# A change to a kernel

A Trainium2 kernel in raw Bass for eight cores. Each change is traced through the code before it is run; then its result is given, and at the end why.

## The inputs

From the reference program:

~~~python
D_MODEL = 2048
BATCH = 1
SEQ = 512
DEPTH = 1
N_HEADS_A = 8
HEAD_DIM_A = 128
D_A = N_HEADS_A * HEAD_DIM_A
MOBA_BLOCK = 256
MOBA_TOPK = 3
Q_CHUNK = 32
N_BUCKETS = 32
MAX_DISTANCE = 128
N_HEADS_B = 8
QK_DIM_B = 128
V_DIM_B = 128
D_B_QK = N_HEADS_B * QK_DIM_B
D_B = N_HEADS_B * V_DIM_B
RET_CHUNK = 128
ROT_BASE = 10000.0
D_PLE = 256
EPS = 1e-6
SPLIT_SIZES = (D_A, D_A, D_A, D_A, D_B_QK, D_B_QK, D_B, D_B, D_MODEL, D_MODEL)
D_IN = sum(SPLIT_SIZES)
kernel_name = 'hybrid_moba_retention_gated_block'
_drawn_inputs = setup_inputs
def setup_inputs(seed: int = 0) -> dict:
    key = jax.random.key(seed)
    ks = jax.random.split(key, 13)
    f32 = jnp.float32
    nrm = lambda k, shape, s: jax.random.normal(k, shape, f32) * s
    return {
        'x': nrm(ks[0], (BATCH, SEQ, D_MODEL), 1.0),
        'p': nrm(ks[1], (DEPTH, BATCH, SEQ, D_PLE), 1.0),
        'g_mix': 1.0 + nrm(ks[2], (DEPTH, D_MODEL), 0.02),
        'w_in': nrm(ks[3], (DEPTH, D_MODEL, D_IN), D_MODEL ** -0.5),
        'w_a': nrm(ks[4], (DEPTH, D_A, D_MODEL), D_A ** -0.5),
        'w_b': nrm(ks[5], (DEPTH, D_B, D_MODEL), D_B ** -0.5),
        'w_out': nrm(ks[6], (DEPTH, D_MODEL, D_MODEL), D_MODEL ** -0.5),
        'g_ple': 1.0 + nrm(ks[7], (DEPTH, D_MODEL), 0.02),
        'w_ple_gate': nrm(ks[8], (DEPTH, D_MODEL, D_MODEL), D_MODEL ** -0.5),
        'w_ple_proj': nrm(ks[9], (DEPTH, D_PLE, D_MODEL), D_PLE ** -0.5),
        'rel_bias': nrm(ks[10], (N_BUCKETS, N_HEADS_A), 0.5),
        'g_final': 1.0 + nrm(ks[11], (D_MODEL,), 0.02),
    }
def setup_inputs(seed=0):
    import zlib
    import numpy as np
    out = dict(_drawn_inputs(seed))
    spreads = {}
    factors = {'g_mix': 4.705, 'g_ple': 8.0, 'rel_bias': 3.112, 'g_final': 2.905}
    for name, (base, spread) in spreads.items():
        noise = np.random.default_rng([zlib.crc32(name.encode()), seed]).standard_normal(out[name].shape)
        drawn = base * np.exp(spread * noise) if base else spread * noise
        out[name] = __import__('jax').numpy.asarray(drawn.astype(out[name].dtype))
    for name, factor in factors.items():
        out[name] = (out[name] * factor).astype(out[name].dtype)
    return out
~~~

## The kernel

This version passes the check below. Parts that the changes do not touch are left out, as marked.

~~~python
from contextlib import ExitStack
import numpy as np
import concourse.bass as bass
from concourse import mybir
CORES = 8
P = 128
S, D = 512, 2048
NH, DH = 8, 128
D_A = NH * DH
D_PLE = 256
EPS = 1e-6
BUCKETS, MAX_DISTANCE = 32, 128
BLOCK = 256
ROT_BASE = 10000.0
MASK = -1.0e30
BIG = 1.0e38
KT = D // P
TT = S // P
OWN = S // CORES
PER = OWN // TT
CH = 512
STEP = 2 * CH
PAIRS = NH // 2
CHUNKS = KT // 2
REV = S + PER
WIDTH = [(TT - kt) * P for kt in range(TT)]
SEEN = [sum(WIDTH[:kt]) for kt in range(TT + 1)]
F32, F32R = mybir.dt.float32, mybir.dt.float32r
ACT = mybir.ActivationFunctionType
ALU = mybir.AluOpType
AX = mybir.AxisListType
COPY = ACT.Copy
SCALE = float(DH) ** -0.5
UNITS = [("q_b", "h", KT), ("q_a", "h", KT), ("z_b", "h", KT), ("z_a", "h", KT), ("g_b0", "h", KT), ("g_b1", "h", KT),
         ("g_a0", "h", KT), ("g_a1", "h", KT), ("ple0", "p", 2), ("ple1", "p", 2), ("b0", "y_b", NH), ("b1", "y_b", NH),
         ("a0", "y_a", NH), ("a1", "y_a", NH), ("out0", "m", KT), ("out1", "m", KT), ("gate0", "x1", KT),
         ("gate1", "x1", KT)]
UNIT = {name: i for i, (name, *_) in enumerate(UNITS)}
ACC = {"q_b": 4, "q_a": 5, "z_b": 4, "z_a": 5, "g_b0": 4, "g_b1": 4, "g_a0": 4, "g_a1": 4, "ple0": 4, "ple1": 4, "b0": 4,
       "b1": 5, "a0": 0, "a1": 2, "out0": 4, "out1": 5, "gate0": 0, "gate1": 3}
TURN_BANK, SCORE_BANK, FOLD_BANK, MEAN_BANK = 6, 7, 5, 2
Y_BANK = 7, 1
RING = 9
HIS = 3
CTX_RING = 3
X_SLOTS, EXTRA_SLOTS = 16, 4
LONG = {"own": 0.87, "keys": 5.45, "fold": 0.87, "fold_turn": 0.45, "scores_a": 3.5, "ctx": 1.75, "val": 0.87,
        "unit_turn": 0.45, "scores_b": 0.87, "turn_p": 0.45, "turn_a": 0.4, "x_rms": 1.7, "y_turn": 0.45}
BLOCK_LONG = 1.52
BLOCKS = "own", "keys", "fold", "val", "xT", "xn"
LEAD = 4.0
SPLIT_AHEAD = 4
class Plan:
    def __init__(self):
        self.entries, self.due = [], []
        self.pe, self.dma, self.s = 9.0, 3.0, 0
        self.own = []
        self.hold = False
    def emit(self, kind, *rest):
        if kind in BLOCKS:
            self.entries.append((kind, self.s) + rest)
            self.s += 1
            self.dma += BLOCK_LONG
        else:
            self.entries.append((kind,) + rest)
        self.pe += LONG.get(kind, 0.0)
    def flush(self, everything=False):
        while self.due and (everything or self.due[0][0] <= self.pe):
            self.emit(*self.due.pop(0)[1])
    def job(self, delay, *entry):
        self.due.append((self.pe + delay, entry))
        self.due.sort(key=lambda d: d[0])
    def step(self, kind, *rest):
        self.emit(kind, *rest)
        self.hold = False
        self.flush()
    def split(self, *block):
        at, passed = len(self.entries), 0
        while at and self.entries[at - 1][0] not in ("keys", "x_square", "split") and passed < SPLIT_AHEAD:
            at -= 1
            passed += self.entries[at][0] in BLOCKS
        self.entries.insert(at, ("split",) + block)
    def want(self, *names):
        for name in names:
            self.own += [(UNIT[name], k) for k in range(UNITS[UNIT[name]][2])]
    def own_step(self):
        u, k = self.own.pop(0)
        self.emit("own", u, k)
        self.flush()
        name, _, steps = UNITS[u]
        if k == steps - 1:
            self.hold = True
            self.job(0.1, "unit_out", u)
            if name[:2] == "q_" or name[0] == "a" or name[:3] == "out":
                self.job(1.4, "unit_turn", u)
                self.job(2.0, "unit_in", u)
            if name[:4] == "gate":
                self.job(1.0, "unit_in", u)
    def fill(self, most=99, least=0):
        n = 0
        while self.own and n < most and (n < least or (not self.hold and self.dma + BLOCK_LONG <= self.pe - LEAD)):
            self.own_step()
            n += 1
def make_plan():
    plan = Plan()
    step, job, fill = plan.step, plan.job, plan.fill
    plan.emit("load", "gains")
    plan.want("q_b", "q_a", "z_b", "z_a", "g_b0", "g_b1", "g_a0", "g_a1", "ple0", "ple1")
    for k in range(CHUNKS):
        plan.split("xT", k)
        plan.split("keys", 0, k)
        plan.emit("xT", k)
        step("keys", 0, k)
        plan.emit("x_square", k)
        if k == 0:
            for name in ("x_f", "eyes", "x_tok"):
                plan.emit("load", name)
            plan.dma += 3.0
            job(0.0, "own_scale")
            job(3.0, "own_rms")
        if k == 3:
            plan.emit("load", "bias")
            plan.emit("load", "turn")
            plan.dma += 2.0
            job(0.0, "bias_row")
        if k == 5:
            plan.emit("load", "decay")
            plan.dma += 3.0
        if k:
            fill()
    job(3.0, "x_rms")
    for j in range(4):
        job(0.0, "k_turn", 0, j)
        job(2.0 + 0.1 * j, "k_sum", 0, j)
    fill(least=6)
    plan.flush()
    for k in range(CHUNKS):
        plan.split("keys", 1, k)
        step("keys", 1, k)
        if k == 1:
            for i in range(2):
                at = 7.0 * i + 4.0
                for delay, name in ((0.0, "scores_b"), (1.2, "decay"), (2.4, "turn_b"), (3.4, "p_b")):
                    job(at + delay, name, i)
        if k == 5:
            plan.emit("load", "bias_table")
        fill()
    for j in range(4):
        job(0.0, "k_turn", 1, j)
        job(2.0 + 0.1 * j, "k_sum", 1, j)
    for i in range(2):
        at = 7.0 * i + 10.0
        for delay, name in ((0.0, "scores_b"), (1.2, "decay"), (2.4, "turn_b"), (3.4, "p_b")):
            job(at + delay, name, 2 + i)
    def context(n):
        step("ctx", n)
        plan.emit("ctx_out", n)
    def turn(c, g):
        plan.emit("fold_turn", c, g)
        plan.emit("fold_in", c, g)
    def fold(c, g):
        step("fold", c, g)
        plan.emit("fold_out", c, g)
    values = []
    def value():
        if values:
            step("val", values.pop(0))
    def scores(c):
        plan.emit("xn", c)
        step("scores_a", c)
        plan.emit("split", "xn", c)
    d = 0
    for c in range(CHUNKS):
        fold(c, 0)
        fill(most=1, least=1)
        value()
        fill(least=1)
        fold(c, 1)
        fill(most=2)
        value()
        fill(least=0 if c else 1)
        turn(c, 0)
        if c >= 4:
            context(d)
            values.append(d)
        if c:
            scores(c - 1)
        else:
            fill(least=1)
        turn(c, 1)
        if c >= 4:
            context(d + 1)
            values.append(d + 1)
            d += 2
    fill(most=1, least=1)
    value()
    fill(least=1)
    value()
    context(d)
    values.append(d)
    scores(CHUNKS - 1)
    for b in range(TT):
        at = 3.2 * b
        for delay, name in ((0.0, "soft"), (2.6, "exp"), (3.4, "norm"), (5.4, "turn_a"), (6.2, "p_a")):
            job(at + delay, name, b)
    context(d + 1)
    values.append(d + 1)
    d += 2
    for d in range(d, 2 * KT, 2):
        fill(most=1, least=1)
        value()
        fill(least=1)
        value()
        if d == KT:
            job(0.3, "y_out", 0)
            job(3.0, "y_turn", 0)
            job(3.6, "y_in", 0)
            plan.flush(everything=True)
        if d == KT + 4:
            plan.want("b0", "b1")
            plan.emit("load", "g_rows")
        fill()
        context(d)
        context(d + 1)
        values += [d, d + 1]
    fill(most=1, least=1)
    value()
    fill(most=1, least=1)
    value()
    job(0.3, "y_out", 1)
    job(1.4, "y_turn", 1)
    job(2.0, "y_in", 1)
    while plan.own:
        plan.own_step()
    plan.flush(everything=True)
    plan.want("a0", "a1")
    while plan.own:
        plan.own_step()
    for name in ("out", "gate"):
        pair = UNIT[name + "0"], UNIT[name + "1"]
        plan.own = [(u, k) for half in range(2) for u in pair for k in range(half * KT // 2, (half + 1) * KT // 2)]
        if name == "gate":
            job(2.5, "x1_rms")
        while plan.own:
            plan.own_step()
    plan.flush(everything=True)
    plan.emit("finish")
    return plan.entries
PLAN = make_plan()
STREAM = [e for e in PLAN if e[0] in BLOCKS]
WEIGHTS = [e for e in STREAM if e[0] not in ("xT", "xn")]
W_OF = {(e[0],) + e[2:]: w for w, e in enumerate(WEIGHTS)}
S_OF = {(e[0],) + e[2:]: e[1] for e in STREAM}
SPLIT_OF = {e[1:]: n for n, e in enumerate(e for e in PLAN if e[0] == "split")}
RING_SLOT = X_SLOTS
HI_SLOT = RING_SLOT + RING
EXTRA_SLOT = HI_SLOT + HIS
SLOTS = EXTRA_SLOT + EXTRA_SLOTS
def share_slots():
    lands, highs = {}, {}
    free = [(RING_SLOT + i, None) for i in range(RING)]
    high = [(HI_SLOT + i, None) for i in range(HIS)]
    queue = list(range(len(STREAM)))
    def give():
        while free and queue:
            lands[queue.pop(0)] = free.pop(0)
    splits_left = 2 * CHUNKS
    for e in PLAN:
        give()
        if e[0] == "split" and S_OF[e[1:]] not in lands:
            raise ValueError(f"{e} comes before a slot for its block")
        if e[0] == "split" and e[1] == "keys":
            highs[S_OF[e[1:]]] = high.pop(0)
            splits_left -= 1
        if e[0] in ("own", "fold", "val", "keys"):
            former = "step", W_OF[(e[0],) + e[2:]]
            free.append((lands[e[1]][0], former))
            if e[0] == "keys":
                (high if len(high) < splits_left else free).append((highs[e[1]][0], former))
        elif e[0] == "split" and e[1] in ("xT", "xn"):
            free.append((lands[S_OF[e[1:]]][0], (e[1], e[2])))
        elif e[0] == "scores_a" and e[1] == CHUNKS - 1:
            free += [(EXTRA_SLOT + i, ("scores_a", e[1])) for i in range(EXTRA_SLOTS)]
        elif e[0] == "ctx" and e[1] >= KT and e[1] % 2:
            i = (e[1] - KT) // 2
            free += [(i, ("ctx", e[1])), (CHUNKS + i, ("ctx", e[1]))]
    give()
    return lands, highs
LANDS, HIGHS = share_slots()
def own_positions(core):
    i, tile = np.arange(OWN) // TT, np.arange(OWN) % TT
    return P * (TT - 1 - tile) + PER * core + PER - 1 - i
def shape_constants(core):
    f = np.float32
    pos = own_positions(core)
    dist = int(pos[0]) - np.arange(REV)
    n = np.maximum(dist, 0)
    exact = BUCKETS // 2
    large = exact + (np.log(np.maximum(n, 1).astype(f) / f(exact)) / f(np.log(MAX_DISTANCE / exact))
                     * f(BUCKETS - exact)).astype(np.int32)
    bucket = np.where(n < exact, n, np.minimum(large, BUCKETS - 1))
    onehot = ((np.arange(BUCKETS)[:, None] == bucket[None]) & (dist >= 0)[None]).astype(f)
    mask = np.broadcast_to(np.where(dist >= 0, f(0), f(MASK)), (NH, REV)).astype(f)
    theta = (f(1) / (f(ROT_BASE) ** np.linspace(0, 1, DH // 2, dtype=f))).astype(f)
    ang = (np.arange(S, dtype=f)[:, None] * theta[None]).astype(f).T
    cos, sin = np.cos(ang).astype(f), np.sin(ang).astype(f)
    cos, sin = np.concatenate([cos, cos]), np.concatenate([-sin, sin])
    gamma = 1.0 - 2.0 ** (-5.0 - np.arange(NH))
    diff = pos[:, None] - np.arange(S)[None, :]
    decay = np.where(diff >= 0, gamma[:, None, None] ** np.maximum(diff, 0), 0.0).astype(f)
    decay = decay.reshape(PAIRS, P, S).transpose(1, 0, 2)
    eye, own = np.eye(P, dtype=f), np.eye(OWN, dtype=f)
    turn = np.stack([cos, sin], axis=1)
    eyes = np.concatenate([eye, np.tile(own, (2, 2))], axis=1)
    return {"c_onehot": onehot, "c_mask": mask, "c_turn": turn, "c_turn_own": np.ascontiguousarray(turn[:, :, pos]),
            "c_decay": np.ascontiguousarray(decay), "c_eyes": eyes}
def hybrid_block(nc, w_stream, x_t, x_n, x_f, x_tok, p_own, gains, g_final, rel_bias, c_onehot, c_mask, c_turn, c_turn_own,
                 c_decay, c_eyes, out):
    bias_row = nc.dram_tensor("bias_row", [NH, REV], F32)
    top = [(nc.sbuf_base + 31) // 32 * 32]
    def place(name, shape, dt=F32):
        offset = top[0]
        top[0] += (4 * int(np.prod(shape[1:])) + 31) // 32 * 32
        assert top[0] <= nc.sbuf_usable_end, (name, top[0], nc.sbuf_usable_end)
        return nc.alloc_sbuf_tensor_at(name, shape, dt, offset=offset), offset
    def overlay(base, size):
        used = [0]
        def put(name, shape, dt=F32):
            offset = base + used[0]
            used[0] += 4 * int(np.prod(shape[1:]))
            assert used[0] <= size, (name, used[0], size)
            return nc.alloc_sbuf_tensor_at(name, shape, dt, offset=offset)
        return put
    KIB = 1024
# ... lines 335 to 342 left out
    over_slots, over_raw = overlay(x_at, 4 * STEP * SLOTS), overlay(x_at, 4 * STEP * SLOTS)
    slots = [over_slots(f"slot{i}", [P, STEP], F32R) for i in range(SLOTS)]
    raw = [over_raw(f"raw{i}", [P, STEP]) for i in range(SLOTS)]
    k_rot, k_at = place("k_rot", [P, 4, S])
# ... lines 347 to 413 left out
    with ExitStack() as ctx:
        bank = [ctx.enter_context(nc.psum_tensor(f"bank{i}", [P, CH], F32)) for i in range(8)]
        key_banks, turn_bank, score_bank, fold_bank = bank[0:4], bank[TURN_BANK], bank[SCORE_BANK], bank[FOLD_BANK]
        moba = bank[0][:, :], bank[1][:, 0:WIDTH[1]], bank[2][:, 0:WIDTH[2]], bank[1][:, WIDTH[1]:CH]
        def sem(name):
            return ctx.enter_context(nc.semaphore(name))
        raw_landed = {slot: sem(f"raw_landed{slot}") for slot in sorted({slot for slot, _ in LANDS.values()})}
        gains_landed, own_landed, row_landed = sem("gains_landed"), sem("own_landed"), sem("row_landed")
        eyes_landed, bias_in_landed, turn_landed = sem("eyes_landed"), sem("bias_in_landed"), sem("turn_landed")
# ... lines 423 to 439 left out
        fold_out_done, fold_turned, qk_hi_ready, qk_lo_ready = (sem("fold_out_done"), sem("fold_turned"), sem("qk_hi_ready"),
                                                                sem("qk_lo_ready"))
        scores_a_done, scaled, gate_summed = sem("scores_a_done"), sem("scaled"), sem("gate_summed")
        gate_finite, cap_ready, biased, max_ready = sem("gate_finite"), sem("cap_ready"), sem("biased"), sem("max_ready")
        exp_done, row_inv_ready, probs_a_ready, p_a_turned = (sem("exp_done"), sem("row_inv_ready"), sem("probs_a_ready"),
                                                              sem("p_a_turned"))
        pA_hi_ready, pA_lo_ready = sem("pA_hi_ready"), sem("pA_lo_ready")
        ctx_done, ctx_ready = sem("ctx_done"), sem("ctx_ready")
        y_squared, y_root, y_inv_ready = sem("y_squared"), sem("y_root"), sem("y_inv_ready")
        y_gated, y_normed, y_turned, y_ready = sem("y_gated"), sem("y_normed"), sem("y_turned"), sem("y_ready")
        b_gated, a_gated, merged_ready, m_ready = sem("b_gated"), sem("a_gated"), sem("merged_ready"), sem("m_ready")
        x1_ready, x1_squared, x1_f_ready = sem("x1_ready"), sem("x1_squared"), sem("x1_f_ready")
        x1_summed, x1_root, inv1_ready, inv1_half_ready = (sem("x1_summed"), sem("x1_root"), sem("inv1_ready"),
                                                           sem("inv1_half_ready"))
        gate_tanh, gate_added, x2_ready, x2_squared, x2_scaled = (sem("gate_tanh"), sem("gate_added"), sem("x2_ready"),
                                                                  sem("x2_squared"), sem("x2_scaled"))
        x2_summed, x2_root, inv2_ready, result_ready = sem("x2_summed"), sem("x2_root"), sem("inv2_ready"), sem("result_ready")
        out_stored = sem("out_stored")
        block = ctx.enter_context(nc.Block())
        def blocks(tile):
            return tile.rearrange("p (b t) -> p b t", t=OWN)
        def tiles(row):
            return row.rearrange("p (j c) -> p j c", c=P)
        def per_token(row):
            return row.unsqueeze(1).broadcast_to([P, NH, OWN])
        def raw_of(s):
            return raw[LANDS[s][0]][:, :]
        def landing(s):
            slot = LANDS[s][0]
            return raw_landed[slot], 16 * sum(LANDS[t][0] == slot for t in range(s + 1))
        def raw_wait(eng, s):
            semaphore, value = landing(s)
            eng.wait_ge(semaphore, value)
        def acc_of(unit):
            return bank[ACC[UNITS[unit][0]]]
        emptied = {"q_b": (nat_ready, 1), "q_a": (nat_ready, 2), "z_b": (z_ready, 1), "z_a": (z_ready, 2),
                   "g_b0": (g_ready, 1), "g_b1": (g_ready, 2), "g_a0": (g_ready, 3), "g_a1": (g_ready, 4),
                   "ple0": (ple_ready, 1), "ple1": (ple_ready, 2), "b0": (b_gated, 1), "b1": (b_gated, 2),
                   "a0": (a_gated, 1), "a1": (a_gated, 2), "out0": (x1_ready, 1), "out1": (x1_ready, 2)}
        def unit_done(eng, unit):
            eng.wait_ge(step_done, W_OF["own", unit, UNITS[unit][2] - 1] + 1)
        def context_bank(n):
            return bank[3 if n % 2 == 0 or n < KT // 2 else FOLD_BANK if n < KT else 0]
        turn_units = [e[1] for e in PLAN if e[0] == "unit_turn"]
        def parts_of(kind, *rest):
            if kind == "xT":
                k = rest[0]
                return [t[:, 2 * k:2 * k + 2, :].rearrange("p k n -> p (k n)") for t in (xT_hi, xT_lo)]
            if kind == "xn":
                k = rest[0]
                return [t[:, 2 * k:2 * k + 2, :, :].rearrange("p k t n -> p (k t n)") for t in (xn_hi, xn_lo)]
            s = S_OF[(kind,) + rest]
            return slots[HIGHS[s][0]][:, :], slots[LANDS[s][0]][:, :]
        def pB_part(weights, kt, pair):
            n = TT - kt
            part = weights[:, SEEN[kt]:SEEN[kt] + n * P].rearrange("p (b h t) -> p h b t", b=n, h=NH)
            return part[:, 2 * pair:2 * pair + 2, :, :]
        def turned_pair(kt):
            n = TT - kt
            part = score_bank[:, kt * P:(kt + 1) * P].rearrange("p (h t b) -> p h b t", h=2, b=TT)
            return part[:, :, 0:n, :]
        turned_fold = turn_bank[:, :].rearrange("p (f n b) -> p f b n", f=2, b=TT)
        def by_block(folded, c, g):
            half = CH // TT // 2
            return folded[:, c % 2, :, :].rearrange("p f (b n) -> p f b n", b=TT)[:, :, :, g * half:(g + 1) * half]
        def pA_part(weights, kt, b):
            return weights[:, SEEN[kt] + b * P:SEEN[kt] + (b + 1) * P]
        @block.sync
        def _(sp):
            def slot_empty(former):
                if former is None:
                    return
                kind, i = former
                if kind == "step":
                    sp.wait_ge(step_done, i + 1)
                elif kind == "scores_a":
                    sp.wait_ge(scores_a_done, i + 1)
                elif kind == "ctx":
                    sp.wait_ge(ctx_done, i + 1)
                else:
                    sp.wait_ge(lo_ready, SPLIT_OF[kind, i] + 1)
                    if kind == "xT":
                        sp.wait_ge(x_squared, i + 1)
            w = 0
            for e in PLAN:
                kind = e[0]
                if kind in BLOCKS:
                    s = e[1]
                    slot_empty(LANDS[s][1])
                    if kind == "xT":
                        src = x_t[e[2]]
                    elif kind == "xn":
                        src = x_n[e[2]]
                    else:
                        src = w_stream[w]
                        w += 1
                    semaphore, _ = landing(s)
                    sp.dma_start(raw_of(s), src).then_inc(semaphore, 16)
                elif kind == "load":
                    what = e[1]
                    if what == "gains":
                        sp.dma_start(g_cols[:, :, :], gains).then_inc(gains_landed, 16)
                    elif what == "x_f":
                        sp.dma_start(h[:, :, :], x_f).then_inc(own_landed, 16)
                    elif what == "eyes":
                        sp.dma_start(eyes[:, :], c_eyes).then_inc(eyes_landed, 16)
                    elif what == "x_tok":
                        sp.dma_start(x_row[:, :, :], x_tok).then_inc(row_landed, 16)
                    elif what == "bias":
                        sp.dma_start(rel_sb[:, :], rel_bias).then_inc(bias_in_landed, 16)
                        sp.dma_start(onehot[:, :], c_onehot).then_inc(bias_in_landed, 16)
                        sp.dma_start(mask_row[:, :], c_mask).then_inc(bias_in_landed, 16)
                        sp.dma_start(p_sb[:, :, :], p_own).then_inc(p_landed, 16)
                    elif what == "turn":
# ... lines 554 to 573 left out
        def _(pool):
            pool.wait_ge(inv_x_ready, 1)
            pool.wait_ge(decay_landed, 16)
            for pair in range(PAIRS):
                for i in range(2):
                    if i:
                        pool.wait_ge(decay_scaled, 2 * pair + 1)
                    pool.tensor_tensor(decay[:, pair, :], decay[:, pair, :], inv_x[:, :], ALU.mult
                                       ).then_inc(decay_scaled, 1)
        @block.tensor
        def _(pe):
            def passes(acc, st_hi, st_lo, mv_hi, mv_lo, first, last):
                pe.matmul(acc, st_hi, mv_hi, start=first, stop=False)
                pe.matmul(acc, st_hi, mv_lo, start=False, stop=False)
                return pe.matmul(acc, st_lo, mv_hi, start=False, stop=last)
            def split_ready(*what):
                pe.wait_ge(hi_ready, SPLIT_OF[what] + 1)
                pe.wait_ge(lo_ready, SPLIT_OF[what] + 1)
            def halves(acc, st, left, right, first, last):
                pe.matmul(acc[0:OWN, :], st, left, start=first, stop=last)
                return pe.matmul(acc[OWN:P, :], st, right, start=first, stop=last)
            def key_bank_empty(n):
                pe.wait_ge(k_cos, n + 1)
                pe.wait_ge(k_swapped, 2 * (n + 1))
            def own_step(s, u, k):
                name, operand, steps = UNITS[u]
                if k == 0:
                    former = [other for other, *_ in UNITS[:u] if ACC[other] == ACC[name]]
                    if former:
                        pe.wait_ge(*emptied[former[-1]])
                    elif name == "q_a":
                        pe.wait_ge(bias_added, 2)
                    if name == "b1":
                        pe.wait_ge(ctx_ready, KT)
                    if name in ("a0", "gate1"):
                        pe.wait_ge(ctx_ready, 2 * KT)
                    if name == "a1":
                        pe.wait_ge(pA_lo_ready, TT)
                    if operand == "h":
                        pe.wait_ge(h_ready, 1)
                    elif operand == "p":
                        pe.wait_ge(p_landed, 16)
                    elif operand in ("y_a", "y_b"):
                        pe.wait_ge(y_ready, 1 if operand == "y_b" else 2)
                if operand == "m" and k in (0, KT // 2):
                    pe.wait_ge(m_ready, 1 if k == 0 else 2)
                if operand == "x1" and k in (0, KT // 2):
                    pe.wait_ge(x1_f_ready, 1 if k == 0 else 2)
                raw_wait(pe, s)
                st = {"h": h, "p": p_sb, "y_a": y_a, "y_b": y_b, "m": m_f, "x1": x1_f}[operand]
                halves(acc_of(u), st[:, k, :], raw_of(s)[:, 0:CH], raw_of(s)[:, CH:], k == 0, k == steps - 1
                       ).then_inc(step_done, 1)
            def keys_step(half, k):
                split_ready("xT", k)
                split_ready("keys", half, k)
                hi, lo = parts_of("keys", half, k)
                for kk in range(2):
                    for j in range(4):
                        if k == 0 and kk == 0 and half:
                            key_bank_empty(j)
                        cols = slice(kk * CH + j * DH, kk * CH + (j + 1) * DH)
                        mm = passes(key_banks[j][:, :], hi[:, cols], lo[:, cols],
                                    xT_hi[:, 2 * k + kk, :], xT_lo[:, 2 * k + kk, :],
                                    k == 0 and kk == 0, k == CHUNKS - 1 and kk == 1)
                mm.then_inc(step_done, 1)
            def fold_step(s, c, g):
# ... lines 640 to 653 left out
            def scores_a_step(c):
                pe.wait_ge(qk_lo_ready, 2 * (c + 1))
                if c == 0:
                    key_bank_empty(7)
                for f in range(2):
                    ft = 2 * c + f
                    hi, lo = tiles(qk_hi[:, c % 2, f, :]), tiles(qk_lo[:, c % 2, f, :])
                    for b in range(TT):
                        w = WIDTH[b]
                        mm = passes(moba[b], hi[:, b, :], lo[:, b, :], xT_hi[:, ft, 0:w], xT_lo[:, ft, 0:w],
                                    ft == 0 and b < 3, ft == KT - 1 and b != 1)
                mm.then_inc(scores_a_done, 1)
            def ctx_bank(n):
                return context_bank(n)
            def ctx_step(n):
                br, d = divmod(n, KT)
                if d == 0:
                    if br == 0:
                        pe.wait_ge(pB_lo_ready, PAIRS)
                    else:
                        pe.wait_ge(pA_lo_ready, TT)
                if br == 0 and d % 2 == 0:
                    split_ready("xn", d // 2)
                if ctx_bank(n) is fold_bank:
                    pe.wait_ge(fold_out_done, 2 * CHUNKS)
# ... lines 679 to 687 left out
            def val_step(s, n):
                br, d = divmod(n, KT)
                pe.wait_ge(ctx_ready, n + 1)
                if d == 0:
                    if br == 0:
                        pe.wait_ge(pB_lo_ready, PAIRS)
                    else:
                        pe.wait_ge(pA_lo_ready, TT)
                raw_wait(pe, s)
                acc = bank[Y_BANK[br]]
                for i in range(PAIRS):
                    for w in range(2):
                        head = 2 * i + w
                        mm = pe.matmul(acc[w * OWN:(w + 1) * OWN, i * P:(i + 1) * P], ctx_sb[:, n % CTX_RING, head * OWN:(head + 1) * OWN],
                                       raw_of(s)[:, head * DH:(head + 1) * DH], start=d == 0 and i == 0,
                                       stop=d == KT - 1 and i == PAIRS - 1)
                mm.then_inc(step_done, 1)
            def turn_row(row):
                for j in range(4):
                    mm = pe.transpose(turn_bank[:, j * P:(j + 1) * P], row[:, j * P:(j + 1) * P], ident)
                return mm
            pe.wait_ge(consts_set, 2)
            for e in PLAN:
                kind = e[0]
                if kind == "own":
                    own_step(*e[1:])
                elif kind == "keys":
                    keys_step(*e[2:])
                elif kind == "fold":
                    fold_step(*e[1:])
                elif kind == "val":
                    val_step(*e[1:])
                elif kind == "scores_a":
                    scores_a_step(e[1])
                elif kind == "ctx":
                    ctx_step(e[1])
                elif kind == "own_rms":
                    pe.wait_ge(own_squared, 1)
                    pe.wait_ge(eyes_landed, 16)
                    pe.matmul(turn_bank[:, 0:1], join, own_ss[:, :], start=True, stop=True).then_inc(own_summed, 1)
                elif kind == "bias_row":
                    pe.wait_ge(bias_in_landed, 48)
                    for i in range(2):
                        part = slice(i * REV // 2, (i + 1) * REV // 2)
                        acc = (score_bank, bank[ACC["q_a"]])[i]
                        pe.matmul(acc[0:NH, 0:REV // 2], rel_sb[:, :], onehot[:, part], start=True, stop=True
                                  ).then_inc(bias_mm, 1)
                elif kind == "x_rms":
                    pe.wait_ge(x_summed, CHUNKS - 1)
                    pe.wait_ge(bias_added, 1)
# ... lines 738 to 740 left out
                    mm.then_inc(x_mean_done, 1)
                elif kind == "scores_b":
                    pair = e[1]
                    pe.wait_ge(q_rotated, 1)
# ... lines 745 to 749 left out
                    for w in range(2):
                        mm = pe.matmul(score_bank[w * OWN:(w + 1) * OWN, :], q_b[:, 2 * pair + w, :],
                                       k_rot[:, (2 * pair + w) % 4, :], start=True, stop=True)
                    mm.then_inc(scores_b_done, 1)
                elif kind == "turn_b":
                    pe.wait_ge(probs_b_ready, e[1] + 1)
                    for kt in range(TT):
                        mm = pe.transpose(score_bank[:, kt * P:(kt + 1) * P], probs[:, kt * P:(kt + 1) * P], ident)
                    mm.then_inc(p_b_turned, 1)
                elif kind == "fold_turn":
                    n = 2 * e[1] + e[2]
                    pe.wait_ge(fold_out_done, n + 1)
                    if n:
                        pe.wait_ge(qk_lo_ready, n)
                    else:
                        pe.wait_ge(q_a_ready, 1)
                        pe.wait_ge(q_rotated, 1)
                    for f in range(2):
                        for i in range(2):
                            to, of = (2 * f + i) * P, (2 * i + f) * P
                            mm = pe.transpose(turn_bank[:, to:to + P], nat[:, n % 2, of:of + P], ident)
                    mm.then_inc(fold_turned, 1)
                elif kind == "turn_a":
                    b = e[1]
                    pe.wait_ge(probs_a_ready, b + 1)
                    for kt in range(TT - b):
                        mm = pe.transpose(moba[b][:, kt * P:(kt + 1) * P], probs_a[:, SEEN[b] + kt * P:SEEN[b] + (kt + 1) * P],
                                          ident)
                    mm.then_inc(p_a_turned, 1)
                elif kind == "y_turn":
                    br = e[1]
                    if br == 0:
                        pe.wait_ge(qk_lo_ready, 2 * CHUNKS)
                        pe.wait_ge(y_normed, 1)
                    else:
                        pe.wait_ge(y_ready, 1)
                        pe.wait_ge(y_gated, 2)
                    turn_row(y_row).then_inc(y_turned, 1)
                elif kind == "unit_turn":
                    u = e[1]
                    name = UNITS[u][0]
                    n = turn_units.index(u)
                    if name in ("q_b", "q_a"):
                        pe.wait_ge(nat_ready, n + 1)
# ... lines 794 to 830 left out
        def _(act):
            act.wait_ge(consts_set, 2)
            act.activation(root_warm[:, :], eps_col[:, :], ACT.Square)
            for e in PLAN:
                kind = e[0]
                if kind == "split":
# ... lines 837 to 839 left out
                    raw_wait(act, s)
                    if what[0] == "xT":
                        i = what[1]
                        act.wait_ge(gains_landed, 16)
# ... lines 844 to 847 left out
                    else:
                        if what[0] == "xn":
                            act.wait_ge(scores_a_done, what[1] + 1)
                        elif HIGHS[s][1] is not None:
                            act.wait_ge(step_done, HIGHS[s][1][1] + 1)
                        act.activation(hi, raw_of(s), COPY).then_inc(hi_ready, 1)
                elif kind == "x_square":
                    i = e[1]
                    if i >= 3:
                        act.wait_ge(x_summed, i - 2)
                    raw_wait(act, S_OF["xT", i])
                    act.activation(x_sq[:, 1 + i % 2 if i else 0, :], raw_of(S_OF["xT", i]), ACT.Square).then_inc(x_squared, 1)
                elif kind == "own_scale":
                    act.wait_ge(row_landed, 16)
# ... lines 862 to 866 left out
                elif kind == "bias_row":
                    act.wait_ge(bias_added, 2)
                    act.dma_start(bias_row[:, :], bias_vec[:, :]).then_inc(bias_stored, 16)
                elif kind == "x_rms":
                    act.wait_ge(x_mean_done, 1)
                    act.activation(inv_x[:, :], score_bank[:, :], ACT.Sqrt, bias=eps_col[:, :], scale=1.0 / D
                                   ).then_inc(x_root, 1)
                elif kind == "unit_out":
# ... lines 875 to 898 left out
                    elif name[:4] == "gate":
# ... lines 900 to 903 left out
                        if i:
                            act.activation(root_warm[:, :], eps_col[:, :], ACT.Sqrt)
                elif kind == "unit_in":
                    u = e[1]
                    name = UNITS[u][0]
                    if name in ("q_b", "q_a"):
# ... lines 910 to 912 left out
                        else:
                            act.wait_ge(q_cos, 1)
                            for to, at in ((0, 64), (64, 0)):
                                act.activation(q_swap[to:to + 64, :, :], blocks(turn_bank[at:at + 64, :]), COPY
                                               ).then_inc(q_swapped, 1)
                    elif name in ("a0", "a1"):
# ... lines 919 to 926 left out
                elif kind == "k_turn":
# ... lines 928 to 931 left out
                    act.wait_ge(k_cos, n + 1)
                    for to, at in ((0, 64), (64, 0)):
                        act.activation(k_swap[to:to + 64, j, :], key_banks[j][at:at + 64, :], COPY).then_inc(k_swapped, 1)
                elif kind == "p_b":
                    pair = e[1]
# ... lines 937 to 942 left out
                elif kind == "fold_out":
                    n = 2 * e[1] + e[2]
                    act.wait_ge(step_done, W_OF[("fold",) + e[1:]] + 1)
                    if n >= 2:
                        act.wait_ge(fold_turned, n - 1)
                    act.activation(nat[:, n % 2, :], fold_bank[:, :], COPY).then_inc(fold_out_done, 1)
                elif kind == "fold_in":
# ... lines 950 to 954 left out
                    act.activation(by_block(qk_hi, c, g), turned_fold, COPY).then_inc(qk_hi_ready, 1)
                elif kind == "exp":
                    b = e[1]
                    act.wait_ge(max_ready, b + 1)
                    part = probs_a[:, SEEN[b]:SEEN[b + 1]]
                    act.activation(part, part, ACT.Exp, bias=neg_max[:, b:b + 1], accum_out=row_sum[:, b:b + 1]
                                   ).then_inc(exp_done, 1)
                elif kind == "p_a":
                    b = e[1]
                    act.wait_ge(p_a_turned, b + 1)
# ... lines 965 to 967 left out
                elif kind == "ctx_out":
                    n = e[1]
                    act.wait_ge(ctx_done, n + 1)
                    if n >= CTX_RING:
                        act.wait_ge(step_done, W_OF["val", n - CTX_RING] + 1)
                    acc = context_bank(n)
                    act.activation(ctx_sb[:, n % CTX_RING, :].rearrange("p (n b) -> p n b", b=TT),
                                   acc[:, :].rearrange("p (b n) -> p n b", b=TT), COPY, scale=gmix_col[:, n % KT:n % KT + 1]
                                   ).then_inc(ctx_ready, 1)
                elif kind == "y_out":
                    if e[1] == 0:
                        act.wait_ge(step_done, W_OF["val", KT - 1] + 1)
                        act.wait_ge(probs_a_ready, TT)
                        act.wait_ge(p_a_turned, TT)
# ... lines 982 to 1001 left out
        def _(dve):
            dve.memset(eps_col[:, :], EPS).then_inc(consts_set, 1)
            dve.memset(ones[:, :], 1.0).then_inc(consts_set, 1)
            for e in PLAN:
# ... lines 1006 to 1115 left out
                elif kind == "k_turn":
                    half, j = e[1:]
                    dve.wait_ge(step_done, W_OF["keys", half, CHUNKS - 1] + 1)
                    dve.wait_ge(turn_landed, 32)
                    if half:
# ... lines 1121 to 1150 left out
                elif kind == "soft":
# ... lines 1152 to 1154 left out
                    if b == 0:
                        dve.wait_ge(scores_a_done, CHUNKS)
                        dve.wait_ge(table_landed, 16 * NH)
                        dve.wait_ge(probs_b_ready, PAIRS)
                    dve.tensor_tensor(part, moba[b], inv_x[:, 0:w], ALU.mult).then_inc(scaled, 1)
                    dve.wait_ge(scaled, b + 1)
                    if b < 2:
                        dve.tensor_reduce(gate_sum[:, :], part[:, 0:BLOCK], AX.X, ALU.add).then_inc(gate_summed, 1)
# ... lines 1163 to 1172 left out
                    else:
                        dve.tensor_tensor(part, part, rel, ALU.add).then_inc(biased, 1)
                        dve.wait_ge(biased, b + 3)
                    dve.tensor_reduce(neg_max[:, b:b + 1], part, AX.X, ALU.max, negate=True).then_inc(max_ready, 1)
                elif kind == "norm":
                    b = e[1]
# ... lines 1179 to 1184 left out
                elif kind == "p_a":
                    b = e[1]
                    dve.wait_ge(pA_hi_ready, b + 1)
                    for kt in range(TT - b):
                        done = dve.tensor_tensor(pA_part(pA_lo, kt, b), moba[b][:, kt * P:(kt + 1) * P],
                                                 pA_part(pA_hi, kt, b).bitcast(F32), ALU.subtract)
                    done.then_inc(pA_lo_ready, 1)
                elif kind == "y_out":
                    br = e[1]
                    dve.wait_ge(step_done, W_OF["val", br * KT + KT - 1] + 1)
                    dve.wait_ge(z_ready, 2)
                    dve.wait_ge(y_turned if br else y_squared, 1)
# ... lines 1197 to 1218 left out
def own_columns(w):
    return w.reshape(P, 4, 2, P).transpose(0, 2, 1, 3).reshape(P, STEP)
def stream_blocks(w_in, w_a, w_b, w_out, w_pg, w_pp):
    at = {name: i * D_A for i, name in enumerate(["q_a", "k_a", "v_a", "z_a", "q_b", "k_b", "v_b", "z_b"])}
# ... lines 1223 to 1252 left out
def to_rows(x):
    return np.ascontiguousarray(x.reshape(OWN, 2, 4, 2, P).transpose(3, 0, 1, 2, 4).reshape(P, 2, CH))
def unpack(rows):
    return rows.reshape(2, OWN, 2, 4, P).transpose(1, 2, 3, 0, 4).reshape(OWN, D)
def kernel(**inputs):
# ... lines 1258 to 1272 left out
    for core in range(CORES):
# ... lines 1274 to 1282 left out
    args = {name: nc.dram_tensor(f"in_{name}", a.shape, F32, kind="ExternalInput").ap() for name, a in maps[0].items()}
    out = nc.dram_tensor("out", [P, 2, CH], F32, kind="ExternalOutput").ap()
# ... lines 1285 to 1288 left out
    for core in range(CORES):
# ... lines 1290 to 1292 left out
~~~

## The check

Each version is built for the chip and then run in the instruction-level simulator with its race detector on. The run must end, and the outputs must be finite and agree with the reference within bounds. A version can fail by a data race, a semaphore race, a deadlock, NaN or inf, wrong values, a read of memory that it has not written, or a refusal by the build. The simulator fills memory that was never written with NaN and refuses most reads of bytes that still belong to an earlier tile.

## Change 1, to the kernel above

~~~diff
--- before.py
+++ after.py
@@ -44,18 +44,22 @@
 HIS = 3
 CTX_RING = 3
 X_SLOTS, EXTRA_SLOTS = 16, 4
-LONG = {"own": 0.87, "keys": 5.45, "fold": 0.87, "fold_turn": 0.45, "scores_a": 3.5, "ctx": 1.75, "val": 0.87,
-        "unit_turn": 0.45, "scores_b": 0.87, "turn_p": 0.45, "turn_a": 0.4, "x_rms": 1.7, "y_turn": 0.45}
-BLOCK_LONG = 1.52
+LONG = {"own": 0.87, "keys": 5.6, "fold": 0.9, "fold_turn": 0.6, "scores_a": 3.85, "ctx": 2.0, "val": 0.9,
+        "unit_turn": 0.65, "scores_b": 1.0, "turn_b": 0.6, "turn_a": 0.55, "x_rms": 2.0, "y_turn": 0.6}
+DRAWN_OUT, DRAWN_OUT_END = 1.06, 180.0
+BLOCK_LONG = 1.53
 BLOCKS = "own", "keys", "fold", "val", "xT", "xn"
 LEAD = 4.0
 SPLIT_AHEAD = 4
+BLOCK_AHEAD = 3
+SOFT = (0.0, 3.4, 4.2, 8.0, 8.7), (3.0, 6.2, 7.0, 10.6, 11.2), (5.6, 8.6, 9.4, 12.6, 13.1), (7.6, 10.4, 11.2, 14.4, 14.9)
+KEPT = 6
 class Plan:
     def __init__(self):
         self.entries, self.due = [], []
         self.pe, self.dma, self.s = 9.0, 3.0, 0
         self.own = []
-        self.hold = False
+        self.hold, self.keep = False, 0
     def emit(self, kind, *rest):
         if kind in BLOCKS:
             self.entries.append((kind, self.s) + rest)
@@ -63,7 +67,7 @@
             self.dma += BLOCK_LONG
         else:
             self.entries.append((kind,) + rest)
-        self.pe += LONG.get(kind, 0.0)
+        self.pe += LONG.get(kind, 0.0) * (DRAWN_OUT if self.pe < DRAWN_OUT_END else 1.0)
     def flush(self, everything=False):
         while self.due and (everything or self.due[0][0] <= self.pe):
             self.emit(*self.due.pop(0)[1])
@@ -92,13 +96,14 @@
             self.hold = True
             self.job(0.1, "unit_out", u)
             if name[:2] == "q_" or name[0] == "a" or name[:3] == "out":
-                self.job(1.4, "unit_turn", u)
-                self.job(2.0, "unit_in", u)
+                late = 1.6 if name[:2] == "q_" else 0.0
+                self.job(1.4 + late, "unit_turn", u)
+                self.job(2.0 + late, "unit_in", u)
             if name[:4] == "gate":
                 self.job(1.0, "unit_in", u)
     def fill(self, most=99, least=0):
         n = 0
-        while self.own and n < most and (n < least or (not self.hold and self.dma + BLOCK_LONG <= self.pe - LEAD)):
+        while len(self.own) > self.keep and n < most and (n < least or (not self.hold and self.dma + BLOCK_LONG <= self.pe - LEAD)):
             self.own_step()
             n += 1
 def make_plan():
@@ -128,7 +133,7 @@
             plan.dma += 3.0
         if k:
             fill()
-    job(3.0, "x_rms")
+    job(5.0, "x_rms")
     for j in range(4):
         job(0.0, "k_turn", 0, j)
         job(2.0 + 0.1 * j, "k_sum", 0, j)
@@ -200,9 +205,8 @@
     values.append(d)
     scores(CHUNKS - 1)
     for b in range(TT):
-        at = 3.2 * b
-        for delay, name in ((0.0, "soft"), (2.6, "exp"), (3.4, "norm"), (5.4, "turn_a"), (6.2, "p_a")):
-            job(at + delay, name, b)
+        for at, name in zip(SOFT[b], ("soft", "exp", "norm", "turn_a", "p_a")):
+            job(at, name, b)
     context(d + 1)
     values.append(d + 1)
     d += 2
@@ -212,12 +216,13 @@
         fill(least=1)
         value()
         if d == KT:
+            assert ("p_a", TT - 1) in plan.entries
             job(0.3, "y_out", 0)
-            job(3.0, "y_turn", 0)
-            job(3.6, "y_in", 0)
-            plan.flush(everything=True)
+            job(7.0, "y_turn", 0)
+            job(7.6, "y_in", 0)
         if d == KT + 4:
             plan.want("b0", "b1")
+            plan.keep = KEPT
             plan.emit("load", "g_rows")
         fill()
         context(d)
@@ -227,8 +232,8 @@
     value()
     fill(most=1, least=1)
     value()
-    job(0.3, "y_out", 1)
-    job(1.4, "y_turn", 1)
+    job(0.1, "y_out", 1)
+    job(1.2, "y_turn", 1)
     job(2.0, "y_in", 1)
     while plan.own:
         plan.own_step()
@@ -246,7 +251,17 @@
     plan.flush(everything=True)
     plan.emit("finish")
     return plan.entries
+def queue_order(plan):
+    order = []
+    for e in plan:
+        if e[0] in BLOCKS or e[0] == "load":
+            at, passed = len(order), 0
+            while e[0] in ("xT", "keys", "xn") and at and order[at - 1][0] == "own" and passed < BLOCK_AHEAD:
+                at, passed = at - 1, passed + 1
+            order.insert(at, e)
+    return order
 PLAN = make_plan()
+QUEUE = queue_order(PLAN)
 STREAM = [e for e in PLAN if e[0] in BLOCKS]
 WEIGHTS = [e for e in STREAM if e[0] not in ("xT", "xn")]
 W_OF = {(e[0],) + e[2:]: w for w, e in enumerate(WEIGHTS)}
@@ -260,7 +275,7 @@
     lands, highs = {}, {}
     free = [(RING_SLOT + i, None) for i in range(RING)]
     high = [(HI_SLOT + i, None) for i in range(HIS)]
-    queue = list(range(len(STREAM)))
+    queue = [e[1] for e in QUEUE if e[0] in BLOCKS]
     def give():
         while free and queue:
             lands[queue.pop(0)] = free.pop(0)
@@ -287,6 +302,8 @@
     give()
     return lands, highs
 LANDS, HIGHS = share_slots()
+LANDINGS = {s: 1 + sum(LANDS[t][0] == LANDS[s][0] for t in before) for before, s in
+            ((order[:i], s) for order in [[e[1] for e in QUEUE if e[0] in BLOCKS]] for i, s in enumerate(order))}
 def own_positions(core):
     i, tile = np.arange(OWN) // TT, np.arange(OWN) % TT
     return P * (TT - 1 - tile) + PER * core + PER - 1 - i
@@ -465,8 +482,7 @@
         def raw_of(s):
             return raw[LANDS[s][0]][:, :]
         def landing(s):
-            slot = LANDS[s][0]
-            return raw_landed[slot], 16 * sum(LANDS[t][0] == slot for t in range(s + 1))
+            return raw_landed[LANDS[s][0]], 16 * LANDINGS[s]
         def raw_wait(eng, s):
             semaphore, value = landing(s)
             eng.wait_ge(semaphore, value)
@@ -520,8 +536,7 @@
                     sp.wait_ge(lo_ready, SPLIT_OF[kind, i] + 1)
                     if kind == "xT":
                         sp.wait_ge(x_squared, i + 1)
-            w = 0
-            for e in PLAN:
+            for e in QUEUE:
                 kind = e[0]
                 if kind in BLOCKS:
                     s = e[1]
@@ -531,8 +546,7 @@
                     elif kind == "xn":
                         src = x_n[e[2]]
                     else:
-                        src = w_stream[w]
-                        w += 1
+                        src = w_stream[W_OF[(kind,) + e[2:]]]
                     semaphore, _ = landing(s)
                     sp.dma_start(raw_of(s), src).then_inc(semaphore, 16)
                 elif kind == "load":
~~~

### Trace

1. The diff, in order.
 - Constants: `LONG` estimates, `DRAWN_OUT`, `BLOCK_LONG`, new `BLOCK_AHEAD`, `SOFT`, `KEPT`. These feed only the plan's clock, its entry order and the DMA order.
 - `Plan`: field `keep`; `emit` scales the clock; `unit_turn`/`unit_in` of q units come 1.6 later; `fill` stops at `keep` blocks.
 - `make_plan`: `x_rms` at 5.0; softmax jobs from `SOFT`; at `d == KT` an assert replaces the full flush, with `y_turn`/`y_in` at 7.0/7.6; `keep = KEPT`; `y_out 1` earlier.
 - `queue_order`, `QUEUE`: the DMA order, with xT/keys/xn moved before at most three own blocks.
 - `share_slots` gives slots in that order; `LANDINGS` gives landing counts.
 - `landing`, SP loop, `w_stream[W_OF[...]]`: follow the new order.

2. Queue order by hand. With o1 o2 o3 o4 before a pair, xT passes o4, o3, o2, giving o1 xT o2 o3 o4. Keys then passes o4, o3, o2 and stops behind xT: o1 xT keys o2 o3 o4. A `load` is never passed, because only `order[at - 1][0] == "own"` may be. Every block appears once, and the tuples keep their plan number `e[1]`.

3. Is the right weight fetched? The old counter ran over blocks other than xT and xn in plan order. `W_OF` enumerates `WEIGHTS`, the same sequence, under key `(e[0],) + e[2:]`, and the SP uses `(kind,) + e[2:]`. For an own entry that is ("own", u, k) on both sides. The source stays right after reordering.

4. Are the landing counts right? The old sum over `range(s + 1)` assumed issue in plan number. `LANDINGS` counts earlier members of the QUEUE order with the same slot and adds 1. A first landing gives 16, a second 32. The next DMA into a slot still follows `slot_empty(LANDS[s][1])`, so a waiter on 16 cannot be met by the second transfer. All 16 increments are awaited, as the Trainium skill's DMA page requires.

5. Can SP wait on an event that needs a later block? Free slots are handed out first in, first out along QUEUE while PLAN is walked. A block consumed before freeing event F had to be in `lands` at its own entry, or the dictionary lookup fails. It was therefore assigned, and so queued, before whichever block receives F's slot. That rules out a cycle for former kinds "step", "ctx" and "scores_a".

6. The exception is former ("xT", k): freed at the split, but SP also waits `x_squared, i + 1`, which is later in the plan. Could ACT be held in between by a `unit_out` whose own block sits behind? A split moves back over at most `SPLIT_AHEAD` = 4 blocks. At that point the nine ring slots already hold roughly those four, the xT, its keys and some beyond. The recipient of the freed slot lies past `x_square` k, so the own steps in between are already supplied. No cycle appears.

7. Does the softmax order hold? Sorted due times: soft0 0, soft1 3.0, exp0 3.4, norm0 4.2, soft2 5.6, exp1 6.2, norm1 7.0, soft3 7.6, turn_a0 8.0, exp2 8.6, p_a0 8.7, norm2 9.4, exp3 10.4, turn_a1 10.6, p_a1 and norm3 11.2, turn_a2 12.6, p_a2 13.1, turn_a3 14.4, p_a3 14.9. For each b the five stay in order, and each kind rises in b, so `scaled >= b + 1`, `max_ready`, `probs_a_ready` and `p_a_turned` count as before.

8. moba[1] and moba[3] share bank 1. Does turn_a1 overwrite scores that soft3 still needs? turn_a1 writes columns 0:384 and soft3 reads 384:512, so no byte overlaps. turn_a1 waits for norm1, which precedes soft3 on DVE, so the printed waits do not order the pair. The former plan had norm1 at 6.6, turn_a1 at 8.6 and soft3 at 9.6, with that pair equally unordered. The new plan puts soft3 ahead of turn_a1 by 3.0, which narrows the overlap. It remains a small bank risk; part of `soft` is left out.

9. Does the assert hold? After the c loop d is 8; two more contexts make it 10. After the soft jobs come ctx 9 (2.0), then three rounds d = 10, 12, 14 of two val (1.8) and two ctx (4.0): 2.0 + 17.4 = 19.4 at least, above 14.9, and `step` flushes each time. `("p_a", 3)` is therefore in the entries at d = 16. This also covers PE ctx 16, which waits `pA_lo_ready, TT`: every turn_a is ahead of it.

10. The removed flush. At d = 16 the two `value()` calls emit val 14 and 15, so `y_out 0` (0.3 later) follows val KT-1. It is emitted after ctx 16 and before ctx_out 16 on ACT; its waits `probs_a_ready, TT` and `p_a_turned, TT` name earlier work. Then ctx 17, val 16, val 17 and ctx 18 bring the sum, ctx 16 included, to at least 7.8, so `y_turn` and `y_in` are emitted by ctx 18.

11. Which banks are live in that window? Branch 0 sums in bank 7, branch 1 in bank 1, contexts 16 and up in banks 3 and 0, and y_turn uses bank 6 after `qk_lo_ready, 2 * CHUNKS`. No new PSUM overlap shows. The SBUF overlays are left out.

12. `keep = 6` leaves six own steps for the last loop. `y_out 1` comes after the first, y_turn and y_in after the second. The b steps read y_b, while a0 waits `y_ready` 2 and `ctx_ready` 2·KT, after the closing flush. The sums in banks 4 and 5 are not disturbed by y_out on bank 1.

13. Does x_rms at 5.0 come too late? Jobs k_sum at 2.0 to 2.3 already preceded it, and `fill(least=6)` advances at least 5.2, so it is emitted before keys half 1. The first scores_b job, which reuses bank 7, is queued after keys(1,1) plus 4.0. For q units, unit_turn at 3.0 and unit_in at 3.6 keep their order; both q units should be done long before fold 0 reuses `nat`.

14. The SP loop now sees only blocks and loads. Should an unprinted SP branch handle another kind, such as `finish`, it would vanish; those lines are left out, and every printed SP branch is a block or a load.

15. Weighing: all traced semaphore counts, slot histories and weight indices follow QUEUE consistently. The riskiest new access is a reordered DMA into a reused slot, closed by `slot_empty(LANDS[s][1])` together with `LANDINGS`. Residual risks are unseen overlays in the longer y_out 0 window and the unseen end of the SP block. The forecast is a pass.

Verdict before the run: it passes the check (chance of passing: 80 in 100).

### Result

The version failed with a data race.

~~~text
PsumBankConflict: PSUM bank conflict (core 0): PE WRITE(bank1) and the earlier DVE READ(bank1) both use PSUM bank 1, partitions 0-31, and nothing orders them: the earlier instruction is DVE instruction #144 and engine PE is only synchronized with DVE instructions through #143.
Prior Instruction I-4113 : DVE TensorTensor out=[dt.float32@probs_a_133_set+1152:[[1280, 128], [1, 128]]] in=[dt.float32@bank1_set+384:[[512, 128], [1, 128]], dt.float32@inv_x_151_set:[[512, 128], [1, 128]]] op=AluOpType.mult  update:S[scaled]++1
Current Instruction I-2494 :  PE Matmult wait:S[probs_a_ready]>=2 out=[dt.float32@bank1_set:[[512, 128], [1, 128]]] in=[dt.float32@eyes_163_set:[[256, 128], [1, 128]], dt.float32@probs_a_133_set+512:[[1280, 128], [1, 128]]] start_tensor_calc=True stop_tensor_calc=True is_transpose=True tile_size=(128, 128) tile_position=(0, 0) 
~~~

## Trying a fix

Step 8 found this pair. DVE #144 is the `scaled` product of soft 3, reading bank1+384; I-2494 is turn_a 1, whose `probs_a_ready` >= 2 reaches only norm 1, #143. `SOFT` put soft 3 between them, so turn_a 1 must also wait for `scaled` to reach 4.

~~~diff
--- before.py
+++ after.py
@@ -787,4 +787,6 @@
                     b = e[1]
                     pe.wait_ge(probs_a_ready, b + 1)
+                    if b == 1:
+                        pe.wait_ge(scaled, TT)
                     for kt in range(TT - b):
                         mm = pe.transpose(moba[b][:, kt * P:(kt + 1) * P], probs_a[:, SEEN[b] + kt * P:SEEN[b] + (kt + 1) * P],
~~~

Each soft adds one to `scaled`, so four means that the last read of bank 1's scores is complete. Soft 3 precedes turn_a 1 in the plan and needs none of its results, so no cycle appears. Turn_a 3 follows norm 3, which stands after p_a 1 on DVE and covers its bank reads. A fault in the later window of y_out 0, whose overlays are left out, could still show. Chance of passing: 77 in 100.

The patched version passed the check.

The run confirms that ordering the transposes of turn_a 1 behind soft 3's multiply removes the conflict, and that no other fault shows in the check; the patched version was not run on a chip. The wait cures the fault and keeps the whole change. It gives up only the freedom of those transposes, and of the TensorE work queued behind them, to start before that multiply is complete. The forecast on turn_a 3 leans partly on left-out lines of `norm` and of ScalarE's `p_a`.

## Why change 1 failed

The Trainium skill's PSUM page decides the case: engines must be kept apart by bank and 32-partition quadrant, so disjoint columns do not help.

The old spacing gave turn_a 1 at 8.6, p_a 1 at 9.4 and soft 3 at 9.6. VectorE's p_a 1 waits `pA_hi_ready` >= 2, which ScalarE likely raises in left-out lines after its wait for `p_a_turned` >= 2, so soft 3 followed the transposes.

That page records wrong reads and a hardware error for overlapping TensorE writes and VectorE reads, so a run on a chip could give wrong values or end with that error; this kernel's timing there is not known.

The trace in hindsight. Step 8 found the pair and dismissed it: "The former plan had norm1 at 6.6, turn_a1 at 8.6 and soft3 at 9.6, with that pair equally unordered." Its times are right, but it omitted p_a 1 at 9.4. The printed `dve.wait_ge(pA_hi_ready, b + 1)` stands before soft 3 on VectorE in that plan and closes the chain from the transposes, provided that the left-out lines of ScalarE's `p_a` raise `pA_hi_ready` as inferred above. The new list in step 7 has soft 3 at 7.6 and p_a 1 at 11.2, so the chain no longer covers the pair. The patched version orders it the other way round, multiply first.

"No byte overlaps" was no closure either, and "narrows the overlap" mistook planned times for ordering. Step 15 then dropped the risk of step 8 from its weighing and called a reordered DMA the riskiest new access.

To carry over. When a schedule change moves one engine's access to a PSUM bank across another engine's access to the same bank and quadrant, list the neighbouring entries of both engines in both orders. Check which wait ordered the pair before and which wait orders it now. Disjoint columns do not excuse a missing wait.
